# Feed-forward weight pieces recut from two k-tiles by 512 columns to one k-tile by 1024 columns, across the loads, the matmul groups and the emptying of the sums

A Trainium2 kernel in raw Bass, reviewed for correctness before it was run.

## The reference

~~~python
import math
import jax, jax.numpy as jnp
from jax import lax
import numpy as np
D_MODEL = 2048
BATCH = 1
SEQ = 256
DEPTH = 1
EPS = 1e-6
BLOCK_Q = 128
CONV_WIDTH = D_MODEL // 2
CONV_GROUPS = 8
CONV_TAPS = 3
FOX_HEAD_DIM = 128
FOX_HEADS = (D_MODEL // 2) // FOX_HEAD_DIM
FOX_WIDTH = FOX_HEADS * FOX_HEAD_DIM
MEM_TOKENS = 256
MEM_HEADS = 4
MEM_HEAD_DIM = (D_MODEL // 2) // MEM_HEADS
MEM_WIDTH = MEM_HEADS * MEM_HEAD_DIM
N_BRANCHES = 3
D_FF = 4 * D_MODEL
IN_COLS = 3 * CONV_WIDTH + 3 * FOX_WIDTH + FOX_HEADS + MEM_WIDTH + N_BRANCHES * D_MODEL
kernel_name = "hybrid_gated_conv_fox_memxattn_block"
def _rms(x, g):
    xf = x.astype(jnp.float32)
    y = xf * lax.rsqrt(jnp.mean(xf * xf, axis=-1, keepdims=True) + EPS)
    return (y * g.astype(jnp.float32)).astype(x.dtype)
def _causal_dwconv(u, w):
    s = u.shape[1]
    up = jnp.pad(u, ((0, 0), (CONV_TAPS - 1, 0), (0, 0)))
    y = w[0] * up[:, 0:s]
    for i in range(1, CONV_TAPS):
        y = y + w[i] * up[:, i:i + s]
    return y
def _forgetting_attention(q, k, v, log_f):
    b, s, h, d = q.shape
    nb = s // BLOCK_Q
    c = jnp.cumsum(log_f, axis=1).transpose(0, 2, 1)
    qh = q.transpose(0, 2, 1, 3)
    kh = k.transpose(0, 2, 1, 3)
    vh = v.transpose(0, 2, 1, 3)
    q_blocks = qh.reshape(b, h, nb, BLOCK_Q, d).transpose(2, 0, 1, 3, 4)
    c_blocks = c.reshape(b, h, nb, BLOCK_Q).transpose(2, 0, 1, 3)
    pos_blocks = jnp.arange(s).reshape(nb, BLOCK_Q)
    kpos = jnp.arange(s)
    scale = 1.0 / math.sqrt(d)
    def one_block(args):
        qb, cb, pb = args
        logits = jnp.einsum('bhqd,bhkd->bhqk', qb, kh,
                            preferred_element_type=jnp.float32) * scale
        logits = logits + (cb[..., None] - c[:, :, None, :])
        logits = jnp.where(pb[:, None] >= kpos[None, :], logits, -jnp.inf)
        p = jax.nn.softmax(logits, axis=-1)
        return jnp.einsum('bhqk,bhkd->bhqd', p.astype(vh.dtype), vh)
    out = lax.map(one_block, (q_blocks, c_blocks, pos_blocks))
    return out.transpose(1, 0, 3, 2, 4).reshape(b, s, h * d)
def _memory_attention(qm, mem, mem_norm_g, w_mem_kv, mem_q_g, mem_k_g):
    b, s, _, _ = qm.shape
    m = mem.shape[1]
    kv = _rms(mem, mem_norm_g) @ w_mem_kv
    km = kv[..., :MEM_WIDTH].reshape(b, m, MEM_HEADS, MEM_HEAD_DIM)
    vm = kv[..., MEM_WIDTH:].reshape(b, m, MEM_HEADS, MEM_HEAD_DIM)
    qm = _rms(qm, mem_q_g)
    km = _rms(km, mem_k_g)
    logits = jnp.einsum('bshd,bmhd->bhsm', qm, km,
                        preferred_element_type=jnp.float32) / math.sqrt(MEM_HEAD_DIM)
    p = jax.nn.softmax(logits, axis=-1)
    out = jnp.einsum('bhsm,bmhd->bshd', p.astype(vm.dtype), vm)
    return out.reshape(b, s, MEM_WIDTH)
def setup_inputs(seed: int = 0) -> dict:
    key = jax.random.key(seed)
    ks = jax.random.split(key, 20)
    f32 = jnp.float32
    def nrm(k, shape, fan_in):
        return jax.random.normal(k, shape, f32) * (fan_in ** -0.5)
    def gain(k, n):
        return 1.0 + 0.02 * jax.random.normal(k, (n,), f32)
    return {
        "x": jax.random.normal(ks[0], (BATCH, SEQ, D_MODEL), f32),
        "mem": jax.random.normal(ks[1], (BATCH, MEM_TOKENS, D_MODEL), f32),
        "norm1_g": gain(ks[2], D_MODEL),
        "w_in": nrm(ks[3], (D_MODEL, IN_COLS), D_MODEL),
        "b_f": jax.random.uniform(ks[4], (FOX_HEADS,), f32, minval=1.0, maxval=4.0),
        "conv_w": nrm(ks[5], (CONV_TAPS, CONV_WIDTH), CONV_TAPS),
        "fox_q_g": gain(ks[6], FOX_HEAD_DIM),
        "fox_k_g": gain(ks[7], FOX_HEAD_DIM),
        "mem_norm_g": gain(ks[8], D_MODEL),
        "w_mem_kv": nrm(ks[9], (D_MODEL, 2 * MEM_WIDTH), D_MODEL),
        "mem_q_g": gain(ks[10], MEM_HEAD_DIM),
        "mem_k_g": gain(ks[11], MEM_HEAD_DIM),
        "w_conv_out": nrm(ks[12], (CONV_WIDTH, D_MODEL), CONV_WIDTH),
        "w_fox_out": nrm(ks[13], (FOX_WIDTH, D_MODEL), FOX_WIDTH),
        "w_mem_out": nrm(ks[14], (MEM_WIDTH, D_MODEL), MEM_WIDTH),
        "w_out": nrm(ks[15], (D_MODEL, D_MODEL), D_MODEL),
        "norm2_g": gain(ks[16], D_MODEL),
        "w_up": nrm(ks[17], (D_MODEL, D_FF), D_MODEL),
        "w_down": nrm(ks[18], (D_FF, D_MODEL), D_FF),
    }
def reference(x, mem, norm1_g, w_in, b_f, conv_w, fox_q_g, fox_k_g, mem_norm_g,
              w_mem_kv, mem_q_g, mem_k_g, w_conv_out, w_fox_out, w_mem_out,
              w_out, norm2_g, w_up, w_down):
    b, s, _ = x.shape
    for _layer in range(DEPTH):
        h = _rms(x, norm1_g)
        proj = h @ w_in
        o = 0
        conv_bg = proj[..., o:o + CONV_WIDTH]; o += CONV_WIDTH
        conv_cg = proj[..., o:o + CONV_WIDTH]; o += CONV_WIDTH
        conv_v = proj[..., o:o + CONV_WIDTH]; o += CONV_WIDTH
        fq = proj[..., o:o + FOX_WIDTH]; o += FOX_WIDTH
        fk = proj[..., o:o + FOX_WIDTH]; o += FOX_WIDTH
        fv = proj[..., o:o + FOX_WIDTH]; o += FOX_WIDTH
        f_logit = proj[..., o:o + FOX_HEADS]; o += FOX_HEADS
        mq = proj[..., o:o + MEM_WIDTH]; o += MEM_WIDTH
        gate_logit = proj[..., o:o + N_BRANCHES * D_MODEL]
        y_conv = conv_bg * _causal_dwconv(conv_cg * conv_v, conv_w)
        o_conv = y_conv @ w_conv_out
        fq = _rms(fq.reshape(b, s, FOX_HEADS, FOX_HEAD_DIM), fox_q_g)
        fk = _rms(fk.reshape(b, s, FOX_HEADS, FOX_HEAD_DIM), fox_k_g)
        fv = fv.reshape(b, s, FOX_HEADS, FOX_HEAD_DIM)
        log_f = jax.nn.log_sigmoid(f_logit.astype(jnp.float32) + b_f.astype(jnp.float32))
        o_fox = _forgetting_attention(fq, fk, fv, log_f) @ w_fox_out
        mq = mq.reshape(b, s, MEM_HEADS, MEM_HEAD_DIM)
        o_mem = _memory_attention(mq, mem, mem_norm_g, w_mem_kv, mem_q_g, mem_k_g) @ w_mem_out
        g = jax.nn.sigmoid(gate_logit).reshape(b, s, N_BRANCHES, D_MODEL)
        merged = g[:, :, 0] * o_conv + g[:, :, 1] * o_fox + g[:, :, 2] * o_mem
        x = x + merged @ w_out
        h2 = _rms(x, norm2_g)
        x = x + jnp.square(jax.nn.relu(h2 @ w_up)) @ w_down
    return x
_drawn_inputs = setup_inputs
def setup_inputs(seed=0):
    import zlib
    import numpy as np
    out = dict(_drawn_inputs(seed))
    spreads = {}
    factors = {'norm1_g': 2.925,
     'fox_q_g': 27.696,
     'fox_k_g': 32.698,
     'mem_norm_g': 8.0,
     'mem_q_g': 8.0,
     'mem_k_g': 8.0,
     'norm2_g': 13.016}
    for name, (base, spread) in spreads.items():
        noise = np.random.default_rng([zlib.crc32(name.encode()), seed]).standard_normal(out[name].shape)
        drawn = base * np.exp(spread * noise) if base else spread * noise
        out[name] = __import__('jax').numpy.asarray(drawn.astype(out[name].dtype))
    for name, factor in factors.items():
        out[name] = (out[name] * factor).astype(out[name].dtype)
    return out
~~~

## The kernel before

This version passed the check below.

Parts that the change does not touch are left out, as marked.

~~~python
from contextlib import ExitStack
import concourse.bass as bass
from concourse import mybir
F32 = mybir.dt.float32
F32R = mybir.dt.float32r
BF16 = mybir.dt.bfloat16
ALU = mybir.AluOpType
ACT = mybir.ActivationFunctionType
AX_X = mybir.AxisListType.X
P = 128
D = 2048
TOK = 2
KT = D // P
CW = D // 2
EPS = 1e-6
NEG = -1e30
FH, MH = 8, 4
D_FF = 4 * D
COLS = 512
PK = 2
WARM = 60
HALVES = 2
PPB = KT // PK
HALF = PPB // 2
RING = 4
C_CONV_B, C_CONV_C, C_CONV_V = 0, CW, 2 * CW
C_FQ, C_FK, C_FV = 3 * CW, 4 * CW, 5 * CW
C_F = 6 * CW
C_MQ = C_F + FH
C_GATE = C_MQ + CW
NBC = CW // COLS
NBD = D // COLS
B_KV = 0
B_MQ = B_KV + NBD
B_FQ = B_MQ + NBC
B_FK = B_FQ + NBC
B_FV = B_FK + NBC
B_CC = B_FV + NBC
B_CV = B_CC + NBC
B_CB = B_CV + NBC
B_GATE = B_CB + NBC
B_PROJ = B_GATE + 3 * NBD
B_WO = B_PROJ + 3 * NBD
B_FF = B_WO + NBD
QUARTERS = D_FF // D
B_END = B_FF + 2 * NBD * QUARTERS
# ... lines 47 to 63 left out
G_MK = 0
G_MQ = G_MK + MH
G_FQ = G_MQ + MH
G_FK = G_FQ + FH // 2
G_CONV = G_FK + FH // 2
G_MERGED = G_CONV + CW // P
G_X2 = G_MERGED + 2 * NBD
G_FF = G_X2 + 2 * NBD
# ... lines 72 to 77 left out
MK_SLOT, MQ_SLOT, FQ_SLOT, FK_SLOT = 28, 60, 76, 92
X_AT = 16
F_SLOT = first(B_MQ)
CONV_SLOT = first(B_GATE)
STRAIGHT = 4
# ... lines 83 to 86 left out
K_ORDER = ((0, 1, 2, 4, 3, 5, 6, 7),) * 3 + ((0, 1, 3, 2, 4, 7, 5, 6),)
FAST_AT = ((4, 7), (4, 7), (4, 7), (2, 5))
FAST_K = (3, 7)
FASTS = sum(len(at) for at in FAST_AT)
GROUPS = KT // PK
WIDE = 2 * COLS
FF_BLOCKS = 2 * D // WIDE
UPS = D // WIDE
FF_PIECES = FF_BLOCKS * 2 * GROUPS
# ... lines 96 to 98 left out
PLAIN_PIECES = FF_PIECES - 2 * FASTS
def ff_piece(q, blk=0, at=0):
    return first(B_FF) + FF_PIECES * q + 2 * (GROUPS * blk + at)
def ff_place(n):
    q, m = divmod(n - first(B_FF), FF_PIECES)
    blk, m = divmod(m, 2 * GROUPS)
    return q, blk, m // 2, m % 2
def is_fast(n):
    if n < first(B_FF):
        return False
# ... lines 109 to 123 left out
R_FQ = R_CW + 3 * (CW // P)
R_FK = R_FQ + 1
R_MQ = R_FK + 1
R_MK = R_MQ + 2
R_WF = R_MK + 2
WF_WIDE = 2 * FH
R_BF = R_WF + KT * FH
R_ALL = R_BF + FH
# ... lines 132 to 135 left out
MEM_T_PARTS = (1, 1, 2, 2, 2, 4, 4)
MEM_SPANS = ((0, 256), (256, 512))
FOX_SPANS = ((0, P), (P, 3 * P))
# ... lines 139 to 147 left out
def build(nc, t, out):
    ctx = ExitStack()
    with ctx:
        def sb(name, shape, dt):
            return ctx.enter_context(nc.sbuf_tensor(name, shape, dt))
        def two_views(name_a, shape_a, dt_a, name_b, shape_b, dt_b):
            with ExitStack() as once:
                a = once.enter_context(nc.sbuf_tensor(name_a, shape_a, dt_a))
            return a, sb(name_b, shape_b, dt_b)
        def sem(name):
            return ctx.enter_context(nc.semaphore(name))
# ... lines 159 to 165 left out
        with ExitStack() as mlp_only:
            comb = mlp_only.enter_context(nc.sbuf_tensor("comb", [P, 5, COLS], F32))
            s_raw = mlp_only.enter_context(nc.sbuf_tensor("s_raw", [P, 4, P], F32))
            a_raw = mlp_only.enter_context(nc.sbuf_tensor("a_raw", [P, 4, P], F32))
        y_parts, conv = two_views("y_parts", [P, 2, CW // P, TOK * P], F32R,
                                  "conv", [P, 2, CW // P, TOK * P], F32)
        with ExitStack() as mlp_only:
            def mlp(name, shape, dt):
                return mlp_only.enter_context(nc.sbuf_tensor(name, shape, dt))
# ... lines 175 to 226 left out
        bank_all = ctx.enter_context(nc.psum_tensor("bank", [P, 8, 512], F32))
        bank = [bank_all[:, i, :] for i in range(8)]
        scores, p_bank, o_bank = bank[4], bank[5], bank[6]
        landed = [sem(f"landed{i}") for i in range(RING)]
        hi_ready, lo_ready = sem("hi_ready"), sem("lo_ready")
        half_landed = [sem(f"half_landed{i}") for i in range(HALVES)]
        hi_half, lo_half, op_hi_half, op_half = (sem("hi_half"), sem("lo_half"),
                                                 sem("op_hi_half"), sem("op_half"))
        warm_ready = sem("warm_ready")
        piece_used = sem("piece_used")
        act_emptied, dve_emptied = sem("act_emptied"), sem("dve_emptied")
        mem_t_landed = [sem(f"mem_t_landed{i}") for i in range(len(MEM_T_PARTS))]
        x_t_landed = [sem(f"x_t_landed{i}") for i in range(KT // 4)]
        mem_landed = [sem(f"mem_landed{i}") for i in range(TOK)]
        x_landed = [sem(f"x_landed{i}") for i in range(TOK)]
# ... lines 242 to 245 left out
        tr_made, tr_hi, tr_taken = sem("tr_made"), sem("tr_hi"), sem("tr_taken")
        squares, var_ready, root_ready = sem("squares"), sem("var_ready"), sem("root_ready")
        mem_scaled, x_scaled = sem("mem_scaled"), sem("x_scaled")
        normed = sem("normed")
        wf_hi, wf_lo, f_made = sem("wf_hi"), sem("wf_lo"), sem("f_made")
        f_rows_ready, f_summed = sem("f_rows_ready"), sem("f_summed")
        abs_ready, exp_ready, one_more, log_ready = (sem("abs_ready"), sem("exp_ready"),
                                                     sem("one_more"), sem("log_ready"))
        nlf_ready, sel_ready = sem("nlf_ready"), sem("sel_ready")
        scores_made, max_ready, exp_done = sem("scores_made"), sem("max_ready"), sem("exp_done")
        p_normed, pt_made, pt_taken = sem("p_normed"), sem("pt_made"), sem("pt_taken")
        pv_made, o_hi, pv_taken = sem("pv_made"), sem("o_hi"), sem("pv_taken")
        pad_ready, y_hi, y_lo = sem("pad_ready"), sem("y_hi"), sem("y_lo")
        merged_ready, x2_ready = sem("merged_ready"), sem("x2_ready")
        norm2_ready = sem("norm2_ready")
        relu_ready, sq_ready = sem("relu_ready"), sem("sq_ready")
        t_made, t_hi_ready, t_lo_ready = sem("t_made"), sem("t_hi_ready"), sem("t_lo_ready")
        fast_landed, fast_made = sem("fast_landed"), sem("fast_made")
        a_copied, s_made = sem("a_copied"), sem("s_made")
        s_hi_ready, s_lo_ready = sem("s_hi_ready"), sem("s_lo_ready")
        c_out, p1_copied, combined = sem("c_out"), sem("p1_copied"), sem("combined")
        x_in, ff_done = sem("x_in"), sem("ff_done")
        dve_step = sem("dve_step")
        tail_ready, stored = sem("tail_ready"), sem("stored")
        w_in = t["w_in"].rearrange("(k p) n -> p k n", p=P)
        w_kv = t["w_mem_kv"].rearrange("(k p) n -> p k n", p=P)
        w_branch = [t[n].rearrange("(k p) n -> p k n", p=P)
                    for n in ("w_conv_out", "w_fox_out", "w_mem_out")]
        w_out = t["w_out"].rearrange("(k p) n -> p k n", p=P)
        w_up = t["w_up"].rearrange("(k p) n -> p k n", p=P)
        w_down = t["w_down"].rearrange("(q k p) n -> q p k n", p=P, k=KT)
        w_down_rows = t["w_down"].rearrange("(k p) n -> p k n", p=P)
        halves = [stage[:, :, :], junk[:].rearrange("p (t n) -> p t n", t=TOK)]
        mem_t_dram, x_t_dram = [t[n].rearrange("p (k m) -> p k m", k=KT) for n in ("mem_t", "x_t")]
        x_dram = t["x"].rearrange("b (t p) n -> p (b t) n", p=P)
        mem_dram = t["mem"].rearrange("b (t p) n -> p (b t) n", p=P)
        out_dram = out.rearrange("b (t p) n -> p (b t) n", p=P)
# ... lines 283 to 301 left out
        def _(sp):
            def load(n, src, base=None):
                if base is not None:
                    sp.wait_ge(lo_ready, base + (n - RING + 1))
                elif n >= RING:
                    sp.wait_ge(lo_ready, n - RING + 1)
                sp.dma_start(raw[n % RING], src).then_inc(landed[n % RING], 16)
            def load_block(b):
                for k in range(0, KT if not B_PROJ <= b < B_WO else CW // P, PK):
                    load(first(b) + k // PK, source(b)[:, k:k + PK, :])
            def load_mem_t(c):
                s = slice(sum(MEM_T_PARTS[:c]), sum(MEM_T_PARTS[:c + 1]))
                sp.dma_start(raw_t[:, s, :], mem_t_dram[:, s, :]).then_inc(mem_t_landed[c], 16)
            load_mem_t(0)
            sp.dma_start(col[:], t["cols"]).then_inc(col_landed, 16)
            for n in range(first(B_MQ)):
                k = PK * (n % PPB)
                if n < HALVES:
                    if n:
                        load_mem_t(2)
                        sp.wait_ge(half_landed[0], 16)
                    sp.dma_start(raw[n][:, 0, :], w_kv[:, k, 0:COLS]).then_inc(half_landed[n], 16)
                    if n == 0:
                        load_mem_t(1)
                    sp.dma_start(raw[n][:, 1, :], w_kv[:, k + 1, 0:COLS]).then_inc(landed[n], 16)
                    continue
                if n == 2:
                    sp.wait_ge(landed[0], 16)
                    load_mem_t(3)
                if n == 3:
                    sp.wait_ge(half_landed[1], 16)
                    load_mem_t(4)
                if n == 4:
                    sp.wait_ge(landed[1], 16)
                if n in (4, 5):
                    load_mem_t(n + 1)
                load(n, source(block_of(n))[:, k:k + PK, :])
                if n in (8, 10):
                    tok = (n - 8) // 2
                    sp.dma_start(mem_sb[:, tok, :], mem_dram[:, tok, :]).then_inc(mem_landed[tok], 16)
                if n in (12, 13, 14, 15):
                    c = n - 12
                    s = slice(4 * c, 4 * (c + 1))
                    sp.dma_start(raw_t[:, s, :], x_t_dram[:, s, :]).then_inc(x_t_landed[c], 16)
                if n in (17, 19):
                    tok = (n - 17) // 2
                    sp.dma_start(x_sb[:, tok, :], x_dram[:, tok, :]).then_inc(x_landed[tok], 16)
            for b in range(B_MQ, B_GATE + STRAIGHT):
                load_block(b)
            with sp.Fori(0, (B_PROJ - B_GATE - STRAIGHT) // 2) as i:
                for n in range(2 * PPB):
                    b, k = divmod(n, PPB)
                    c = bass.ds(i * (2 * COLS) + (C_GATE + COLS * (STRAIGHT + b)), COLS)
                    load(first(B_GATE + STRAIGHT) + n, w_in[:, PK * k:PK * k + PK, c],
                         base=i * (2 * PPB))
            for b in range(B_PROJ, B_FF):
                load_block(b)
            def load_ff(n, src, base=0):
                if is_fast(n):
                    if freed_by(n) < 0:
                        sp.wait_ge(merged_ready, NBD)
                    else:
                        sp.wait_ge(lo_ready, base + (freed_by(n) + 1))
                    sp.dma_start(raw_f[:].rearrange("p (k s) n -> p k (s n)", k=PK), src).then_inc(fast_landed, 16)
                    return
                sp.wait_ge(lo_ready, base + (freed_by(n) + 1))
                slot = plain(n) % RING
                sp.dma_start(raw[slot], src).then_inc(landed[slot], 16)
            for n in load_order(0):
                _, blk, at, side = ff_place(n)
                k = slice(PK * K_ORDER[blk][at], PK * (K_ORDER[blk][at] + 1))
                c = WIDE * (blk % UPS) + COLS * side
                if is_fast(n) and side:
                    continue
                width = WIDE if is_fast(n) else COLS
                load_ff(n, w_up[:, k, c:c + width] if blk < UPS else w_down[0, :, k, c:c + width])
            with sp.Fori(0, QUARTERS - 1) as i:
                for n in load_order(1):
                    _, blk, at, side = ff_place(n)
                    k = slice(PK * K_ORDER[blk][at], PK * (K_ORDER[blk][at] + 1))
                    c = WIDE * (blk % UPS) + COLS * side
                    if is_fast(n) and side:
                        continue
                    width = WIDE if is_fast(n) else COLS
                    if blk < UPS:
                        src = w_up[:, k, bass.ds(i * D + (D + c), width)]
                    else:
                        src = w_down_rows[:, bass.ds(i * KT + (KT + k.start), PK), c:c + width]
                    load_ff(n, src, base=i * FF_PIECES)
            for c in range(NBD - 1):
                sp.wait_ge(ff_done, 2 * FF_BLOCKS * (QUARTERS - 1) + 2 * UPS + c + 1)
                sp.dma_start(out_dram[:, :, COLS * c:COLS * (c + 1)],
                             x_sb[:, :, COLS * c:COLS * (c + 1)]).then_inc(stored, 16)
            for tok in range(TOK):
                sp.wait_ge(tail_ready, tok + 1)
                sp.dma_start(out_dram[:, tok, D - COLS:D],
                             x_sb[:, tok, D - COLS:D]).then_inc(stored, 16)
            sp.wait_ge(stored, 16 * (NBD - 1 + TOK))
        @block.gpsimd
        def _(pool):
            pool.memset(ident[:], 0.0).then_inc(zeroed, 1)
            pool.memset(ident_h[:], 0.0).then_inc(zeroed, 1)
            pool.memset(upto, 1.0).then_inc(zeroed, 1)
            pool.memset(mask[:], 0.0).then_inc(zeroed, 1)
            pool.wait_ge(zeroed, 4)
            for m in (ident, ident_h):
# ... lines 408 to 417 left out
        def _(act):
            def split(n, base=0, base16=0):
                slot = plain(n) % RING
                act.wait_ge(landed[slot], base16 + 16 * (plain(n) // RING + 1))
                if n >= RING:
                    act.wait_ge(piece_used, base + (n - RING + 1))
                act.activation(whi[n % RING], raw[slot], ACT.Copy).then_inc(hi_ready, 1)
            def empty(b, outs, scale, func=ACT.Copy, base=0):
                act.wait_ge(piece_used, base + (end(b) + 1))
                for tok in range(TOK):
                    src = bank[banks_of(b)[tok]]
                    if len(outs[tok].shape) == 3:
                        src = src.rearrange("p (c n) -> p c n", n=P)
                    last = act.activation(outs[tok], src, func, scale=scale[:, tok:tok + 1])
                last.then_inc(act_emptied, 1)
            def by_head(region, c):
# ... lines 434 to 462 left out
            def first_piece(n):
                for j, op_sem, w_landed, w_sem in ((0, op_hi_half, half_landed[n], hi_half),
# ... lines 465 to 470 left out
                    act.wait_ge(w_landed, 16)
                    act.activation(whi[n][:, j, :], raw[n][:, j, :], ACT.Copy).then_inc(w_sem, 1)
            def operand_hi_raw(i, dst, k, gain):
                for j in range(PK):
# ... lines 475 to 587 left out
            def t_upper(f, n_before, base=0, base_n=0):
                if n_before is not None:
                    act.wait_ge(piece_used, base_n + (n_before + 1))
                for h in range(2):
                    act.wait_ge(t_made, base * 3 + (3 * f + 1 + 2 * h))
                    act.activation(t_hi[:, 2 * h:2 * h + 2, :], t_raw[:, 2 * h:2 * h + 2, :],
                                   ACT.Copy).then_inc(t_hi_ready, 1)
            def fast_upper(n, f, base=0, base_f=0):
                act.wait_ge(fast_landed, base_f * 16 + 16 * (f + 1))
                act.wait_ge(piece_used, base + (n + 2 - RING))
                r = n % RING
                act.activation(whi_all[:, r:r + 2, :].rearrange("p r n -> p (r n)")[:, COLS:],
# ... lines 600 to 633 left out
            def quarter(q, i):
                by_n, by16, by_b, by_8, by_f = (i * FF_PIECES, i * (PLAIN_PIECES * 16 // RING), i * FF_BLOCKS,
                                                i * (2 * FF_BLOCKS), i * FASTS)
                def upper(blk, at, sides=(0, 1)):
                    for side in sides:
                        split(ff_piece(q, blk, at) + side, base=by_n, base16=by16)
                        if q == 0:
                            wo_events(ff_piece(q, blk, at) + side)
                def left(blk, at):
                    upper(blk, at, (0,))
                def right(blk, at):
                    upper(blk, at, (1,))
                def fast(blk, at):
                    n = ff_piece(q, blk, at)
                    fast_upper(n, fast_index(q, blk, at), base=by_n, base_f=by_f)
                    if q == 0:
                        for side in range(2):
                            wo_events(n + side)
                def t_hi_of(blk, at):
                    before = [n for n in range(ff_piece(0), ff_piece(q, blk, at)) if is_fast(n)]
                    t_upper(fast_index(q, blk, at), before[-1] if before else None, base=by_f, base_n=by_n)
                def block_of_sums(blk):
                    return (q, blk - 1, FF_BLOCKS * q + blk - 1) if blk else (q - 1, FF_BLOCKS - 1, FF_BLOCKS * q - 1)
                def p1_copy(of):
                    pq, pblk, number = of
                    act.wait_ge(fast_made, by_f * 5 + (5 * last_fast(pq, pblk) + 3))
                    if number:
                        act.wait_ge(ff_done, by_8 + 2 * number)
                    act.activation(comb[:, 3, :], bank[P1], ACT.Copy).then_inc(p1_copied, 1)
                def c_copy(blk, side):
                    pq, pblk, number = block_of_sums(blk)
                    if GROUPS - 1 in FAST_AT[pblk]:
                        act.wait_ge(fast_made, by_f * 5 + (5 * last_fast(pq, pblk) + 1 + side))
                    else:
                        act.wait_ge(piece_used, by_n + (ff_piece(q, blk) - 1 + side))
                    if number:
                        act.wait_ge(ff_done, by_8 + 2 * number)
                    act.wait_ge(tr_made, by_8 + (G_FF + GROUPS * pq + 4 * min(pblk, UPS)))
                    act.activation(halves[side], bank_all[:, 2 * side:2 * side + 2, :], ACT.Copy).then_inc(c_out, 1)
                def relu_square(blk, side):
                    at = FF_BLOCKS * q + blk - 1
                    z, count = halves[side], 2 * (UPS * q + blk - 1) + side + 1
                    if q == 0 and blk == 1 and side == 0:
                        act.wait_ge(norm2_ready, 1)
                    act.wait_ge(ff_done, by_8 + (2 * at + side + 1))
                    for tok in range(TOK):
                        act.activation(z[:, tok, :], z[:, tok, :], ACT.Relu,
                                       scale=r_2[:, tok:tok + 1]).then_inc(relu_ready, 1)
                    act.wait_ge(relu_ready, by_8 + TOK * count)
                    act.activation(z, z, ACT.Square).then_inc(sq_ready, 1)
                def act_hi(blk, side):
                    for a in range(2):
                        pair = 4 * (blk - 1) + 2 * side + a
                        g = G_FF + GROUPS * q + pair
                        if pair in FAST_K:
                            act.wait_ge(tr_made, by_8 + (g + 1))
# ... lines 690 to 768 left out
        def _(dve):
# ... lines 770 to 802 left out
            def plain_lo(g, k, dst, base=0, bk=None):
                dve.wait_ge(tr_hi, base + (hi_groups(g) + 1))
                dve.tensor_tensor(dst[:, 1, k:k + PK, :],
                                  bank[tr_bank(g) if bk is None else bk].rearrange("p (c n) -> p c n", c=PK),
                                  dst[:, 0, k:k + PK, :].bitcast(F32),
                                  ALU.subtract).then_inc(tr_taken, 1)
            def variance(ss, n, width):
                step(dve.tensor_scalar(var[:, 0:n], ss, 1.0 / width, EPS, ALU.mult, ALU.add))
                dve.sem_inc(var_ready, 1)
# ... lines 812 to 847 left out
            for n in range(first(B_GATE + STRAIGHT)):
# ... lines 849 to 955 left out
                for b in (B_CV, B_CV + 1):
                    if n == taken_at(b):
                        dve.wait_ge(piece_used, end(b) + 1)
                        dve.wait_ge(act_emptied, emptied(B_CV - 1))
                        v = conv_u.rearrange("p (c t n) -> p c t n", t=TOK, n=P)
# ... lines 961 to 1016 left out
            def add_to_x(b, j, base=0, basee=0):
                dve.wait_ge(piece_used, base + (end(b) + 1))
                dve.wait_ge(dve_emptied, basee + (emptied(b) - 1))
                for tok in range(TOK):
# ... lines 1021 to 1049 left out
            def fast_lower(n, base=0):
# ... lines 1051 to 1053 left out
                dve.tensor_tensor(lo, raw_f[:, 1:4, :].rearrange("p k n -> p (k n)"), hi.bitcast(F32),
                                  ALU.subtract).then_inc(lo_ready, 2)
            def combine(number, f, n_end, part, base=0, base_f=0, base_n=0):
                if part == 0:
                    dve.wait_ge(p1_copied, base + (number + 1))
                    dve.wait_ge(fast_made, base_f * 5 + (5 * f + 4))
                    dve.tensor_tensor(comb[:, 4, :], bank[P6], comb[:, 3, :], ALU.add).then_inc(combined, 1)
                if part == 1:
                    dve.wait_ge(fast_made, base_f * 5 + (5 * f + 5))
                    dve.wait_ge(combined, base * 3 + (3 * number + 1))
                    dve.tensor_tensor(comb[:, 2, :], bank[P7], comb[:, 4, :], ALU.add).then_inc(combined, 1)
                if part == 2:
                    dve.wait_ge(piece_used, base_n + (n_end + 1))
                    dve.wait_ge(combined, base * 3 + (3 * number + 2))
                    dve.tensor_tensor(comb[:, 0:2, :], comb[:, 2:5:2, :],
                                      bank[P5].unsqueeze(1).to_broadcast([P, 2, COLS]),
# ... lines 1070 to 1078 left out
            def result(at, side, dst, base=0):
                dve.wait_ge(c_out, base * 2 + (2 * at + side + 1))
                dve.tensor_tensor(dst, halves[side], comb[:, 2 * side:2 * side + 2, :],
                                  ALU.add).then_inc(ff_done, 1)
# ... lines 1083 to 1103 left out
            for n in range(first(B_PROJ), first(B_FF)):
                split(n)
                for j in range(NBD):
                    for branch in range(3):
                        b = B_PROJ + 3 * j + branch
                        if n != taken_at(b):
                            continue
                        dve.wait_ge(piece_used, end(b) + 1)
                        dve.wait_ge(act_emptied, emptied(B_PROJ - 1))
                        if branch == 0 and j:
# ... lines 1114 to 1129 left out
            def quarter(q, i):
# ... lines 1131 to 1157 left out
                def up_result(blk, side):
                    number = FF_BLOCKS * q + blk
                    dve.wait_ge(combined, by_b * 3 + 3 * (number + 1))
                    result(number, side, halves[side], base=by_b)
                def down_result(dq, blk, side):
                    dve.wait_ge(x_in, i * UPS + (UPS * dq + blk - UPS + 1))
                    result(FF_BLOCKS * dq + blk, side, x_half(blk - UPS, side), base=by_b)
                if q:
# ... lines 1166 to 1238 left out
            x_to_sums(last, UPS - 1)
            dve.wait_ge(x_in, UPS * QUARTERS)
            dve.wait_ge(piece_used, ff_piece(QUARTERS) - 1)
            dve.tensor_tensor(x_half(UPS - 1, 0), bank_all[:, 0:2, :], comb[:, 0:2, :],
                              ALU.add).then_inc(ff_done, 1)
            dve.wait_ge(piece_used, ff_piece(QUARTERS))
            for tok in range(TOK):
                dve.tensor_tensor(x_sb[:, tok, D - COLS:D], bank[2 + tok], comb[:, 2 + tok, :],
                                  ALU.add).then_inc(tail_ready, 1)
        @block.tensor
        def _(pe):
            def products(n, b, k, lhs, tiles, base=0, halves=False):
                if not halves:
                    pe.wait_ge(lo_ready, base + (n + 1))
                hi, lo = whi[n % RING], wlo[n % RING]
                for kk in range(PK):
                    if halves:
                        pe.wait_ge((op_half, op_ready)[kk], n + 1)
                        pe.wait_ge((lo_half, lo_ready)[kk], n + 1)
                    for tok in range(TOK):
                        s = slice(P * tok, P * (tok + 1))
                        dst = bank[banks_of(b)[tok]]
                        for i, (part, w) in enumerate(((1, hi), (0, hi), (0, lo))):
                            last = pe.matmul(dst, lhs[:, part, k + kk, s], w[:, kk, :],
                                             start=(k + kk == 0 and i == 0),
                                             stop=(k + kk == tiles - 1 and i == 2))
                last.then_inc(piece_used, 1)
            def bank_free(b, base_a=0, base_d=0):
                if b < 2:
# ... lines 1268 to 1272 left out
            def transposes(g, sources, bk=None):
# ... lines 1274 to 1276 left out
                last.then_inc(tr_made, 1)
            def token_tiles(src, k):
                return [src[:, tok, P * (k + j):P * (k + j + 1)] for j in range(PK) for tok in range(TOK)]
            def head_tiles(region, at):
# ... lines 1281 to 1309 left out
            for m in range(first(B_GATE + STRAIGHT)):
# ... lines 1311 to 1345 left out
                for k in range(MH + FH):
# ... lines 1347 to 1365 left out
                    if m == s + 6:
# ... lines 1367 to 1378 left out
                        else:
                            h = k - MH
                            v = slice(P * h, P * (h + 1))
                            pe.wait_ge(act_emptied, emptied(B_FV + h // 4))
                            pe.matmul(o_bank[:, 0:256], v_sb[:, 0, v], prob_t[:, 0:256],
# ... lines 1384 to 1396 left out
                if m == first(b):
                    bank_free(b)
                products(m, b, PK * (m - first(b)), lhs_b if b < B_MQ else lhs_a, KT,
                         halves=m < HALVES)
            with pe.Fori(0, (B_PROJ - B_GATE - STRAIGHT) // 2) as i:
                for j in range(2 * PPB):
                    m = first(B_GATE + STRAIGHT) + j
                    b, k = block_of(m), j % PPB
                    if k == 0:
                        bank_free(b, base_a=i * 2)
                    products(m, b, PK * k, lhs_a, KT, base=i * (2 * PPB))
            def wo_events(m):
                for j in range(NBD):
# ... lines 1410 to 1415 left out
            for m in range(first(B_PROJ), first(B_FF)):
# ... lines 1417 to 1420 left out
                            g = G_MERGED + 2 * j + a
                            pe.wait_ge(merged_ready, j + 1)
                            pe.wait_ge(tr_taken, g - 3)
                            transposes(g, token_tiles(stage, PK * a))
                wo_events(m)
                if m == first(b):
                    bank_free(b)
                if b < B_WO:
                    branch = (b - B_PROJ) % 3
                    if m == first(B_PROJ):
                        pe.wait_ge(y_lo, CW // P)
                        pe.wait_ge(pv_taken, MH + FH)
                    lhs, at = ((y_parts, 0), (lhs_b, 0), (lhs_b, CW // P))[branch]
                    products(m, b, PK * (m - first(b)), lhs[:, :, at:at + CW // P, :], CW // P)
                    continue
                if b == B_WO:
                    pe.wait_ge(tr_taken, G_MERGED + m - first(b) + 1)
                products(m, b, PK * (m - first(b)), lhs_a, KT)
            def half_group(n, side, k, at, lhs, stops):
                pe.wait_ge(lo_ready, n + 1)
                hi, lo = whi[n % RING], wlo[n % RING]
                for kk in range(PK):
                    for tok in range(TOK):
                        for i, (part, w) in enumerate(((1, hi), (0, hi), (0, lo))):
                            last = pe.matmul(bank[2 * side + tok],
                                             lhs[:, part, PK * k + kk, P * tok:P * (tok + 1)], w[:, kk, :],
                                             start=(at + kk == 0 and i == 0),
                                             stop=(tok in stops and kk == PK - 1 and i == 2))
                last.then_inc(piece_used, 1)
            def fast_group(n, q, blk, at, lhs, sums):
                k, r = K_ORDER[blk][at], n % RING
                u, begins, ends = FAST_K.index(k), at == FAST_AT[blk][0], at == FAST_AT[blk][-1]
                b11, b22, b21 = [[w[:, r:r + 2, :].rearrange("p r (k n) -> p (r k) n", k=PK)[:, c, :]
                                  for w in (whi_all, wlo_all)] for c in (1, 2, 3)]
                t1, t2, t3, t4 = [(t_hi[:, c, :], t_lo[:, c, :]) for c in (T_1, T_2, T_3, T_4)]
                a11, a12 = [[lhs[:, part, PK * k + c, P:2 * P] for part in range(2)] for c in range(PK)]
                a22 = [lhs[:, part, PK * k + 1, 0:P] for part in range(2)]
                s1, s2, s3, s4 = [[sums[:, part, u, c, :] for part in range(2)]
                                  for c in (S_1, S_2, S_3, S_4)]
                def product(to, a, b):
                    own, closes = to >= P5, ends if to >= P5 else at == GROUPS - 1
                    for i, (part, w_part) in enumerate(((1, 0), (0, 0), (0, 1))):
                        ins = pe.matmul(bank[to], a[part], b[w_part], start=(own and begins and i == 0),
                                        stop=(closes and i == 2))
                    return ins
                pe.wait_ge(t_lo_ready, fast_index(q, blk, at) + 1)
# ... lines 1467 to 1470 left out
                if begins:
                    number = FF_BLOCKS * q + blk
                    if number == 0:
                        pe.wait_ge(dve_emptied, emptied(B_FF - 1))
                        pe.wait_ge(tr_taken, G_FF)
                    else:
                        pe.wait_ge(combined, 3 * number)
                        if 0 < blk <= UPS:
                            pe.wait_ge(tr_taken, G_FF + GROUPS * q + 4 * blk)
                product(P1, a11, b11).then_inc(fast_made, 1)
                product(P6, s2, t2).then_inc(fast_made, 1)
                product(P7, s3, t3).then_inc(fast_made, 1)
                product(P5, s1, t1).then_inc(piece_used, 2)
            def act_transposes(q, blk, side):
                pe.wait_ge(sq_ready, 2 * (UPS * q + blk - 1) + side + 1)
                for a in range(2):
                    transposes(G_FF + GROUPS * q + 4 * (blk - 1) + 2 * side + a,
                               token_tiles(halves[side], PK * a), bk=4 + 2 * side + a)
            turns = {(blk, 2, side): side for blk in (1, 2) for side in range(2)}
            for n in range(ff_piece(0), ff_piece(QUARTERS)):
                q, blk, at, side = ff_place(n)
                k, number = K_ORDER[blk][at], FF_BLOCKS * q + blk
                lhs, sums = (lhs_b, s_up) if blk < UPS else (act_parts, s_down)
                if is_fast(n):
                    if number == 0:
                        wo_events(n)
                        if side == 0:
                            continue
                        pe.wait_ge(tr_taken, G_X2 + k + 1)
                        pe.wait_ge(s_lo_ready, FAST_K.index(k) + 1)
                    if side == 0:
                        continue
                    if blk == UPS:
                        pe.wait_ge(tr_taken, G_FF + GROUPS * q + k + 1)
                        pe.wait_ge(s_lo_ready, 2 * (q + 1) + FAST_K.index(k) + 1)
                    fast_group(n - 1, q, blk, at, lhs, sums)
                    continue
                if (blk, at, side) in turns:
                    act_transposes(q, blk, turns[blk, at, side])
                if at == 0 and number == 0:
                    pe.wait_ge(dve_emptied, emptied(B_WO + 2))
                elif at == 0:
                    pe.wait_ge(c_out, 2 * (number - 1) + side + 1)
                if number == 0:
                    wo_events(n)
                    pe.wait_ge(tr_taken, G_X2 + k + 1)
                if blk == UPS:
                    pe.wait_ge(tr_taken, G_FF + GROUPS * q + k + 1)
                plain_last = GROUPS - 1 not in FAST_AT[blk]
                stops = ()
                if at == GROUPS - 1:
                    stops = (0, 1)
                elif at == GROUPS - 2 and not plain_last and side == 0:
                    stops = (0,)
                half_group(n, side, k, at, lhs, stops)
_INS = ["x", "mem", "x_t", "mem_t", "cols", "w_in", "w_mem_kv", "w_conv_out", "w_fox_out",
        "w_mem_out", "w_out", "w_up", "w_down"]
def tiles(a):
    return a.reshape(-1, P, a.shape[-1]).transpose(1, 0, 2).reshape(P, -1)
def kernel(**inputs):
    import numpy as np
    import concourse.bacc as bacc
    from concourse.bass_utils import run_bass_kernel_spmd as run
    inputs = dict(inputs)
    for name in ("x", "mem"):
        inputs[name + "_t"] = tiles(np.asarray(inputs[name])[0].T)
    gains = [np.asarray(inputs[n]).reshape(-1, P).T
             for n in ("norm1_g", "mem_norm_g", "norm2_g", "conv_w", "fox_q_g", "fox_k_g",
                       "mem_q_g", "mem_k_g")]
    inputs["cols"] = np.concatenate(
        gains + [tiles(np.asarray(inputs["w_in"])[:, C_F:C_F + FH]),
                 np.broadcast_to(np.asarray(inputs["b_f"]), (P, FH))], axis=1)
    nc = bacc.Bacc("TRN2", target_bir_lowering=False, num_devices=1)
    arrays, aps = {}, {}
    for name in _INS:
        a = np.ascontiguousarray(inputs[name])
        arrays[f"in_{name}"] = a
        aps[name] = nc.dram_tensor(f"in_{name}", a.shape, mybir.dt.from_np(a.dtype),
                                   kind="ExternalInput").ap()
    out = nc.dram_tensor("out", inputs["x"].shape, F32, kind="ExternalOutput").ap()
# ... lines 1551 to 1553 left out
~~~

## The change

Each plain feed-forward piece now carries one k-tile of weights over the full 1024-column block instead of two k-tiles over half of it. The DMA of each plain piece then reads longer contiguous rows, and one piece feeds all four accumulator banks. The ring, the splits into upper and lower parts and the piece counts stay as they were. A new semaphore, `left_made`, tells the scalar engine that the left pair of banks is complete before the closing piece has finished the right pair.

~~~diff
--- before.py
+++ after.py
@@ -260,8 +260,9 @@
         norm2_ready = sem("norm2_ready")
         relu_ready, sq_ready = sem("relu_ready"), sem("sq_ready")
         t_made, t_hi_ready, t_lo_ready = sem("t_made"), sem("t_hi_ready"), sem("t_lo_ready")
         fast_landed, fast_made = sem("fast_landed"), sem("fast_made")
+        left_made = sem("left_made")
         a_copied, s_made = sem("a_copied"), sem("s_made")
         s_hi_ready, s_lo_ready = sem("s_hi_ready"), sem("s_lo_ready")
         c_out, p1_copied, combined = sem("c_out"), sem("p1_copied"), sem("combined")
         x_in, ff_done = sem("x_in"), sem("ff_done")
@@ -365,29 +366,31 @@
                     sp.dma_start(raw_f[:].rearrange("p (k s) n -> p k (s n)", k=PK), src).then_inc(fast_landed, 16)
                     return
                 sp.wait_ge(lo_ready, base + (freed_by(n) + 1))
                 slot = plain(n) % RING
-                sp.dma_start(raw[slot], src).then_inc(landed[slot], 16)
+                sp.dma_start(raw_all[:, slot:slot + 1, :], src).then_inc(landed[slot], 16)
             for n in load_order(0):
                 _, blk, at, side = ff_place(n)
                 k = slice(PK * K_ORDER[blk][at], PK * (K_ORDER[blk][at] + 1))
-                c = WIDE * (blk % UPS) + COLS * side
+                c = WIDE * (blk % UPS)
                 if is_fast(n) and side:
                     continue
-                width = WIDE if is_fast(n) else COLS
-                load_ff(n, w_up[:, k, c:c + width] if blk < UPS else w_down[0, :, k, c:c + width])
+                if not is_fast(n):
+                    k = slice(k.start + side, k.start + side + 1)
+                load_ff(n, w_up[:, k, c:c + WIDE] if blk < UPS else w_down[0, :, k, c:c + WIDE])
             with sp.Fori(0, QUARTERS - 1) as i:
                 for n in load_order(1):
                     _, blk, at, side = ff_place(n)
                     k = slice(PK * K_ORDER[blk][at], PK * (K_ORDER[blk][at] + 1))
-                    c = WIDE * (blk % UPS) + COLS * side
+                    c = WIDE * (blk % UPS)
                     if is_fast(n) and side:
                         continue
-                    width = WIDE if is_fast(n) else COLS
+                    if not is_fast(n):
+                        k = slice(k.start + side, k.start + side + 1)
                     if blk < UPS:
-                        src = w_up[:, k, bass.ds(i * D + (D + c), width)]
+                        src = w_up[:, k, bass.ds(i * D + (D + c), WIDE)]
                     else:
-                        src = w_down_rows[:, bass.ds(i * KT + (KT + k.start), PK), c:c + width]
+                        src = w_down_rows[:, bass.ds(i * KT + (KT + k.start), k.stop - k.start), c:c + WIDE]
                     load_ff(n, src, base=i * FF_PIECES)
             for c in range(NBD - 1):
                 sp.wait_ge(ff_done, 2 * FF_BLOCKS * (QUARTERS - 1) + 2 * UPS + c + 1)
                 sp.dma_start(out_dram[:, :, COLS * c:COLS * (c + 1)],
@@ -663,10 +666,12 @@
                 def c_copy(blk, side):
                     pq, pblk, number = block_of_sums(blk)
                     if GROUPS - 1 in FAST_AT[pblk]:
                         act.wait_ge(fast_made, by_f * 5 + (5 * last_fast(pq, pblk) + 1 + side))
+                    elif side == 0:
+                        act.wait_ge(left_made, i + (pq + 1))
                     else:
-                        act.wait_ge(piece_used, by_n + (ff_piece(q, blk) - 1 + side))
+                        act.wait_ge(piece_used, by_n + ff_piece(q, blk))
                     if number:
                         act.wait_ge(ff_done, by_8 + 2 * number)
                     act.wait_ge(tr_made, by_8 + (G_FF + GROUPS * pq + 4 * min(pblk, UPS)))
                     act.activation(halves[side], bank_all[:, 2 * side:2 * side + 2, :], ACT.Copy).then_inc(c_out, 1)
@@ -1435,18 +1440,23 @@
                     continue
                 if b == B_WO:
                     pe.wait_ge(tr_taken, G_MERGED + m - first(b) + 1)
                 products(m, b, PK * (m - first(b)), lhs_a, KT)
-            def half_group(n, side, k, at, lhs, stops):
+            def k_tile(n, number, k, at, lhs, ends_left, ends_all):
                 pe.wait_ge(lo_ready, n + 1)
-                hi, lo = whi[n % RING], wlo[n % RING]
-                for kk in range(PK):
+                hi, lo = [w[:, n % RING, :].rearrange("p (s n) -> p s n", s=2) for w in (whi_all, wlo_all)]
+                first_of_block, closing = at == 0 and n % 2 == 0, n % 2 == 1
+                for side in range(2):
+                    if first_of_block and number:
+                        pe.wait_ge(c_out, 2 * (number - 1) + side + 1)
                     for tok in range(TOK):
+                        ends = closing and (ends_all or ends_left and side == tok == 0)
                         for i, (part, w) in enumerate(((1, hi), (0, hi), (0, lo))):
                             last = pe.matmul(bank[2 * side + tok],
-                                             lhs[:, part, PK * k + kk, P * tok:P * (tok + 1)], w[:, kk, :],
-                                             start=(at + kk == 0 and i == 0),
-                                             stop=(tok in stops and kk == PK - 1 and i == 2))
+                                             lhs[:, part, k, P * tok:P * (tok + 1)], w[:, side, :],
+                                             start=(first_of_block and i == 0), stop=(ends and i == 2))
+                    if side == 0 and closing and ends_all:
+                        last.then_inc(left_made, 1)
                 last.then_inc(piece_used, 1)
             def fast_group(n, q, blk, at, lhs, sums):
                 k, r = K_ORDER[blk][at], n % RING
                 u, begins, ends = FAST_K.index(k), at == FAST_AT[blk][0], at == FAST_AT[blk][-1]
@@ -1508,22 +1518,16 @@
                 if (blk, at, side) in turns:
                     act_transposes(q, blk, turns[blk, at, side])
                 if at == 0 and number == 0:
                     pe.wait_ge(dve_emptied, emptied(B_WO + 2))
-                elif at == 0:
-                    pe.wait_ge(c_out, 2 * (number - 1) + side + 1)
                 if number == 0:
                     wo_events(n)
                     pe.wait_ge(tr_taken, G_X2 + k + 1)
                 if blk == UPS:
                     pe.wait_ge(tr_taken, G_FF + GROUPS * q + k + 1)
                 plain_last = GROUPS - 1 not in FAST_AT[blk]
-                stops = ()
-                if at == GROUPS - 1:
-                    stops = (0, 1)
-                elif at == GROUPS - 2 and not plain_last and side == 0:
-                    stops = (0,)
-                half_group(n, side, k, at, lhs, stops)
+                k_tile(n, number, PK * k + side, at, lhs, at == GROUPS - 2 and not plain_last,
+                       at == GROUPS - 1)
 _INS = ["x", "mem", "x_t", "mem_t", "cols", "w_in", "w_mem_kv", "w_conv_out", "w_fox_out",
         "w_mem_out", "w_out", "w_up", "w_down"]
 def tiles(a):
     return a.reshape(-1, P, a.shape[-1]).transpose(1, 0, 2).reshape(P, -1)
~~~

## The check

The check is the build for the chip, then a run in the instruction-level simulator with its race detector on. The run must end, and the outputs must be finite and agree with the reference within bounds. The ways it can end:

A. it passes
B. a data race: two accesses to the same memory (SBUF, PSUM or DRAM) that nothing orders, a PSUM bank conflict among them
C. a semaphore race: a wait that different increments can meet, or an increment or clear that is not ordered with a wait and can change what the wait sees
D. deadlock or hang: instructions wait on each other for ever, whether the build finds the cycle, the simulator stops, or the run times out
E. NaN or inf turns up in an output or on the way
F. wrong values: finite, but they differ from the reference by more than the check allows
G. a read of memory that was never written or still holds another tile's data, or an access out of bounds
H. the build refuses the kernel: no space, an operand or instruction that the hardware rules do not allow, or a check of the builder such as low-precision accumulation
I. the chip stops the program with an error

## The review, before the run

**Least trusted place: readers of banks 0 to 3 that infer "left half finished" from `piece_used`.**
- In the old cut, a pair's side 0 piece wrote only banks 0 and 1, and its side 1 piece only banks 2 and 3. A count one short of the block's end therefore meant that banks 0 and 1 were final.
- In the new cut, `k_tile` loops `for side in range(2)`, so every piece writes all four banks.
- Two readers relied on the old meaning.

**Reader 1, ACT `c_copy`.**
- It now waits `left_made, i + (pq + 1)` for side 0 and `by_n + ff_piece(q, blk)` for side 1.
- `left_made` rises only when `closing and ends_all`. That needs a plain piece at `at == 7`, and with `FAST_AT` this happens only in block 3, so it rises once per quarter.
- If the repeated body is `quarter(1, i)`, the block 0 copy has pq = 0 and waits for i + 1, which is the right count.
- The increment sits on the last side 0 matmul, and matmuls finish in order. Safe.

**Reader 2, the DVE tail.**
- The last block of the last quarter is not copied by ACT. DVE reads the banks itself: `dve.wait_ge(piece_used, ff_piece(QUARTERS) - 1)`, then `dve.tensor_tensor(x_half(UPS - 1, 0), bank_all[:, 0:2, :], comb[:, 0:2, :], ...)`. The change leaves this alone.
- Let F = `ff_piece(QUARTERS)` = first(B_FF) + 256. `K_ORDER[3][7]` is 6, so piece F-2 is k-tile 12 and piece F-1 is k-tile 13, both plain.
- `piece_used` reaches F-1 when k-tile 12 is done. k-tile 13 then issues six matmuls into banks 0 and 1, three per bank.
- Nothing orders those six before the DVE read. The preceding `x_in` wait concerns x and the sums, not PE. PE does not wait for this DVE read before that piece's writes either.
- DVE can therefore read an open sum while PE writes the same bank and partitions. The Trainium skill's PSUM page says that a TensorE write overlapping a VectorE access in one bank and quadrant is a collision.
- A read that wins the race would also lack k-tile 13 in 512 output columns.
- The tail's second wait, for F, still covers banks 2 and 3.

**Bank reuse at a block start.** `first_of_block and number` waits for `c_out` at `2 * (number - 1) + side + 1` before each side's first write. This protects the ACT copies.

**Deadlock.** The first piece of a block now needs both copies before it counts as used. That hangs only if ACT places `split(ff_piece + 4)` ahead of `c_copy(blk, 1)`, because that split waits for the first piece. The ACT schedule is not shown. Both copies become available at the end of the previous block, so such an order is unlikely.

**Block 0 of the feed-forward.** `dve_emptied, emptied(B_WO + 2)` already guarded all four banks for both sides. The wait still precedes the first piece.

**Start and stop flags.**
- first(B_FF) and `FF_PIECES` = 64 are both even, so `n % 2` equals the side.
- Each bank gets one start, at `at == 0` on the even piece.
- Bank 0 closes at group 6 when a fast group ends the block. All four banks close at group 7 otherwise.

**Layouts.**
- A slot is 1024 wide per partition. `raw_all[:, slot:slot + 1, :]` is [128, 1, 1024], and the source slice has one k-tile by `WIDE`.
- The split copies the whole slot. The `(s n)` view then puts columns 0 to 511 at s = 0, matching `w[:, side, :]`.
- The loader's k-tile `k.start + side` matches PE's `PK * k + side`.
- `w_down_rows` uses a length of 1. Fast pieces keep both k-tiles.

**Ring.** Each plain piece still gives one `landed` completion, one `hi_ready`, one `lo_ready` and one `piece_used`. `freed_by` and the slot numbers are unaffected.

**Numerics.** The same products are summed in another order in fp32, well within any sensible bound.

Chances: A 4%, B 84%, C 1%, D 5%, E 0%, F 3%, G 1%, H 2%, I 0%.

Forecast: B.

## The result

The version failed with a data race.

~~~text
PsumBankConflict: PSUM bank conflict (core 0): DVE READ(bank) and the earlier PE WRITE(bank) both use PSUM bank 0, partitions 0-31, and nothing orders them: the earlier instruction is PE instruction #7327 and engine DVE is only synchronized with PE instructions through #7324. Two engines may not access one 2048-byte PSUM bank within the same 32-partition quadrant at the same time, reads included and whether or not their bytes overlap (here partitions 0-127 on PE and 0-127 on DVE): the bank is one single-ported RAM per partition and the hardware does not arbitrate. On trn2 the NEFF runs to completion and NRT reports TRAINIUM_NC_ERROR_TYPE_PSUM_COLLISION (NRT_EXEC_COMPLETED_WITH_ERR, code 1004), a colliding read can return corrupted data and a colliding Activation or DVE write is mostly dropped; measured for every pairing of a PE write, an Activation read or write and a DVE read or write in one block, clean across quadrants and across banks. Order the two with a semaphore wait, or put them on different banks. (neuron-cc's scheduler fences such pairs, in a pass concourse does not run; Tile serializes the accesses to each PSUM bank.)
Prior Instruction I-13316 :  PE Matmult out=[dt.float32@bank_set:[[4096, 128], [1, 512]]] in=[dt.float32r@wlo_set+3072:[[4096, 128], [1, 512]], dt.float32r@lhs_a_set+3328:[[8192, 128], [1, 128]]] start_tensor_calc=False stop_tensor_calc=True tile_size=(128, 128) tile_position=(0, 0) 
Current Instruction I-5594 : DVE TensorTensor wait:S[piece_used]>=575 out=[dt.float32@x_sb_set+1024:[[4096, 128], [2048, 2], [1, 512]]] in=[dt.float32@bank_set:[[4096, 128], [1, 1024]], dt.float32@comb_set:[[2560, 128], [1, 1024]]] op=AluOpType.add  update:S[ff_done]++1
~~~

## The repair

A later version passed the same check. Against the failing version:

~~~diff
--- before.py
+++ after.py
@@ -1237,19 +1237,19 @@
             quarter(0, 0)
             with dve.Fori(0, QUARTERS - 1) as i:
                 quarter(1, i)
             last = FF_BLOCKS * QUARTERS - 1
             for part in range(3):
                 combine(last, last_fast(QUARTERS - 1, FF_BLOCKS - 1),
                         ff_piece(QUARTERS - 1, FF_BLOCKS - 1, FAST_AT[-1][-1]) + 1, part)
             x_to_sums(last, UPS - 1)
             dve.wait_ge(x_in, UPS * QUARTERS)
-            dve.wait_ge(piece_used, ff_piece(QUARTERS) - 1)
+            dve.wait_ge(left_made, QUARTERS)
             dve.tensor_tensor(x_half(UPS - 1, 0), bank_all[:, 0:2, :], comb[:, 0:2, :],
                               ALU.add).then_inc(ff_done, 1)
             dve.wait_ge(piece_used, ff_piece(QUARTERS))
             for tok in range(TOK):
                 dve.tensor_tensor(x_sb[:, tok, D - COLS:D], bank[2 + tok], comb[:, 2 + tok, :],
                                   ALU.add).then_inc(tail_ready, 1)
         @block.tensor
         def _(pe):
             def products(n, b, k, lhs, tiles, base=0, halves=False):
~~~

## Why

**The fault.** The change gave each plain feed-forward piece all four sum banks. One DVE wait still assumed that a piece writes only one pair.

In the earlier version, the side 0 piece of a pair wrote banks 0 and 1 and the side 1 piece wrote banks 2 and 3. The final sums were read directly by DVE after this wait:

`dve.wait_ge(piece_used, ff_piece(QUARTERS) - 1)`

One piece short of the end meant that only the side 1 piece was outstanding, so banks 0 and 1 were final. In `k_tile`, `for side in range(2)` makes every piece write `bank[2 * side + tok]` for both sides. One piece short of the end now means that both pairs are still open.

**The numbers.**
- The blocks before `B_FF` take 30·8 + 12·4 + 4·8 = 320 pieces, so first(B_FF) = 320.
- `FF_PIECES` is 64 and there are four quarters, so `ff_piece(QUARTERS)` is 576. The wait is for 575, as the message prints: `wait:S[piece_used]>=575`.
- That value is reached when piece 574 completes. Its weights are k-tile 12, since `K_ORDER[3][7]` is 6. Piece 575 carries k-tile 13.

The prior instruction belongs to piece 575. Its left operand offset is 3328 = 13·256, which is k-tile 13, upper part, token tile 0. Its weight offset in `wlo_set` is 3072 = 3·1024, and 575 % 4 is 3, side 0. It carries `stop_tensor_calc=True`, so it is the third and closing bank 0 product.

The tool says that DVE is ordered after PE only through #7324 and that the conflict is with #7327. That fits three matmuls for bank 0 in the last piece, directly after the instruction that completed piece 574.

PE does not wait for this DVE read before starting piece 575, and DVE does not wait for piece 575 before reading `bank_all[:, 0:2, :]`. Both touch bank 0 on all partitions, and nothing orders them.

**The repair.** One line changes: the DVE wait becomes `dve.wait_ge(left_made, QUARTERS)`.

`left_made` is raised under `if side == 0 and closing and ends_all`. A plain group at `at == 7` exists only in block 3 of a quarter, because blocks 0 to 2 have 7 in `FAST_AT`. The count therefore rises once per quarter and reaches 4 with the last quarter.

The increment is on the last side 0 matmul, after both token tiles. Once it arrives, banks 0 and 1 hold all of their products. The remaining matmuls of piece 575 write only banks 2 and 3, which the following wait for `ff_piece(QUARTERS)` still guards.

This is a cure: it orders the read after the producing matmul and restores the intended overlap with the right half. Every other printed line of the repair is unchanged context. In particular, the loads, the layouts, the start and stop flags and the ACT `c_copy` waits passed as they stood.

Waiting for `piece_used` at 576 before both reads should also order them, at the cost of that overlap (not run).

**Not settled.** The failing run reported the conflict, not an output comparison. It does not show whether the simulated output would also have been wrong.

## On a chip

Yes, harm is possible. The Trainium skill's PSUM page says that a TensorE write overlapping a VectorE access in one bank and quadrant raises a collision, is not arbitrated, and can return wrong data. By the code, a read that comes early enough without overlapping would still lack some or all of k-tile 13's products; whether either happens in a given run depends on timing.

## The review in hindsight

The review was right and named the exact line. The deciding step was asking which readers took `piece_used` to mean that the left half is finished, once "every piece writes all four banks". It found two: `c_copy`, which the change had converted, and the DVE tail, about which it said "The change leaves this alone." Counting pieces F-2 and F-1 as k-tiles 12 and 13 then gave six unordered matmuls. The tool's operand offsets confirm k-tile 13.

One small step was stated more firmly than the shown code allows: "The preceding `x_in` wait concerns x and the sums, not PE". The lines that raise `x_in` are left out. The tool's "only synchronized with PE instructions through #7324" later bore it out. The Numerics line was also slightly off, without consequence: by the printed code each bank receives its plain products in the same order as before.

## What to carry to other kernels

When a change alters what one unit of work writes, a wait on that unit's counter can change meaning, even where its number still adds up. List all waits on the counter on every engine, including the epilogue after the loops, and restate for each which banks are final at that value. If a new semaphore replaces the old meaning for one reader, look for other readers that need it too. Put the increment on the last matmul that writes the banks in question.
